# A change to a kernel

A Trainium2 kernel in Tile. Each change is traced through the code before it is run; then its result is given, and at the end why.

## The inputs

From the reference program:

~~~python
D_MODEL = 1024
BATCH = 1
SEQ = 512
DEPTH = 1
DEC_BATCH = 8
DEC_SEQ = 1
PAST_LEN = 4096
PAGE_SIZE = 128
M_HEADS = 4
M_HEAD_DIM = 128
M_WIDTH = M_HEADS * M_HEAD_DIM
M_CONV = 4
M_CHUNK = 64
N_HEADS = 8
N_KV_HEADS = 2
N_GROUP = N_HEADS // N_KV_HEADS
N_HEAD_DIM = 64
N_WIDTH = N_HEADS * N_HEAD_DIM
N_KV_WIDTH = 2 * N_KV_HEADS * N_HEAD_DIM
CMP_BLOCK = 32
CMP_STRIDE = 16
SLC_BLOCK = 64
N_SELECT = 16
WINDOW = 512
WIN_QBLOCK = 128
SEL_QBLOCK = 32
ATTN_SCALE = N_HEAD_DIM ** -0.5
REL_BUCKETS = 32
REL_MAX_DIST = 128
PEER_HEADS = 8
PEER_KEYS = 128
PEER_EXPERTS = PEER_KEYS * PEER_KEYS
PEER_QDIM = 256
PEER_TOPK = 16
PEER_TOKEN_BLOCK = 128
DN_ALPHA = (2 * DEPTH) ** 0.25
DN_BETA = (8 * DEPTH) ** -0.25
LN_EPS = 1e-5
NEG = -1e30
FORCE_SCORE = 1e4
IN_WIDTHS = (M_WIDTH, M_WIDTH, M_WIDTH, M_HEADS, M_HEADS, N_WIDTH, N_KV_WIDTH, N_KV_WIDTH, N_KV_WIDTH, 3 * N_HEADS, D_MODEL, D_MODEL)
IN_DIM = sum(IN_WIDTHS)
_first_inputs = setup_inputs
~~~

The reference program's inputs, by name, type and shape:

~~~text
x_prompt: float32 [1, 512, 1024]
x_sample: float32 [8, 1, 1024]
cache_cmp_kv: float32 [1, 320, 128, 2, 2, 64]
cache_slc_kv: float32 [1, 320, 128, 2, 2, 64]
page_table: int32 [8, 32]
state_win_kv: float32 [1, 8, 512, 2, 2, 64]
state_mlstm_C: float32 [1, 8, 4, 128, 128]
state_mlstm_n: float32 [1, 8, 4, 128]
state_mlstm_m: float32 [1, 8, 4]
state_mlstm_conv: float32 [1, 8, 3, 512]
w_in: float32 [1, 1024, 4896]
m_conv_w: float32 [1, 4, 512]
m_conv_b: float32 [1, 512]
m_wq: float32 [1, 4, 128, 128]
m_wk: float32 [1, 4, 128, 128]
m_gate_bias: float32 [1, 2, 4]
m_norm_g: float32 [1, 512]
cmp_pe: float32 [1, 2, 32, 64]
cmp_w1: float32 [1, 2, 2048, 64]
cmp_w2: float32 [1, 2, 64, 64]
rel_bias: float32 [32, 8]
w_up_m: float32 [1, 512, 1024]
w_up_n: float32 [1, 512, 1024]
w_out: float32 [1, 1024, 1024]
ln1_g: float32 [1, 1024]
ln1_b: float32 [1, 1024]
ln2_g: float32 [1, 1024]
ln2_b: float32 [1, 1024]
peer_wq: float32 [1, 1024, 2048]
peer_subkeys: float32 [1, 2, 128, 128]
peer_u: float32 [1, 16384, 1024]
peer_v: float32 [1, 16384, 1024]
~~~

## The kernel

This version passes the check below. Parts that the changes do not touch are left out, as marked.

~~~python
import math
from contextlib import ExitStack
import numpy as np
import concourse.bass as bass
import concourse.tile as tile
from concourse import mybir
F32 = mybir.dt.float32
FR = mybir.dt.float32r
I32 = mybir.dt.int32
U32 = mybir.dt.uint32
AF = mybir.ActivationFunctionType
OP = mybir.AluOpType
AX = mybir.AxisListType
PSUM = bass.MemoryType.PSUM
NT = 4
TP = 512
TS = 8
TA = TP + TS
HT = TA // 2
T0 = 128
TR = TA - T0
NEG = -1e30
NL, NR = 6, 3
# ... lines 24 to 30 stand in the diff
LN_EPS = 1e-5
ALPHA = 2.0 ** 0.25
KSC = 128 ** -0.5
def body(tc, I, O):
    nc = tc.nc
    V, A, T, G, S = nc.vector, nc.scalar, nc.tensor, nc.gpsimd, nc.sync
    def pool(stack, name, bufs=1, side="left"):
        return stack.enter_context(tc.tile_pool(name=name, bufs=bufs, side=side, reuse_waits="tile"))
    es = ExitStack()
    cst = pool(es, "cst")
    sm = pool(es, "sm", 3)
    dr = es.enter_context(tc.tile_pool(name="dr", bufs=1, space=bass.MemoryType.DRAM))
    banks, act = {}, {}
    def psum(stack, name, **n):
        banks.clear()
# ... lines 46 to 51 stand in the diff
    def copy(i, out, in_, scale=None):
        if i % 2 == 0:
            A.activation(out, in_, AF.Copy, scale=1.0 if scale is None else scale)
        elif scale is None:
            V.tensor_copy(out, in_)
        else:
            V.tensor_scalar(out, in_, scale, None, op0=OP.mult)
    def split(hi, lo, raw, gps=False):
        A.activation(hi, raw, AF.Copy)
        (G if gps else V).tensor_tensor(lo, raw, hi.bitcast(F32), op=OP.subtract)
    def gelu2(out, x, t):
        A.activation(t, x, AF.Square, scale=math.sqrt(0.044715))
        V.scalar_tensor_tensor(t, t, 1.0, x, op0=OP.add, op1=OP.mult)
        A.activation(t, t, AF.Tanh, scale=math.sqrt(2.0 / math.pi))
        V.scalar_tensor_tensor(out, t, 1.0, x, op0=OP.add, op1=OP.mult)
    ct = cst.tile([128, CONST_ARR.shape[1]], F32, name="consts")
    A.dma_start(ct, I["consts"])
    cc = {name: ct[0:p, o:o + n] for name, (p, o, n) in CONSTS.items()}
    ident = cc["ident"]
    ones = cst.tile([128, 128], F32, name="ones")
    V.memset(ones, 1.0)
    nhalf = cst.tile([128, 32], F32, name="nhalf")
    V.memset(nhalf, -0.5)
    gb = cst.tile([4, 2], F32, name="gb")
    A.dma_start(gb, I["gate_bias"])
    cwb = cst.tile([128, 4, 5], F32, name="cwb")
    A.dma_start(cwb, I["conv_wb"])
    esR = ExitStack()
    resA = pool(esR, "resA")
    mT = resA.tile([128, 4, TA], F32, name="mT")
    nT = resA.tile([128, 4, TA], F32, name="nT")
    x0 = resA.tile([128, 1024], F32, name="x0")
    esQ = ExitStack()
    resB = pool(esQ, "resB", 1, "right")
    esM = ExitStack()
    ap_ = pool(esM, "samp", 1, "right")
    qT = resB.tile([128, 4, TA], F32, name="qT")
    gsig = resB.tile([128, 5, 24], F32, name="gsig")
    esB = ExitStack()
    mp = pool(esB, "mp", 1, "right")
    esK = ExitStack()
    kp = pool(esK, "kp", 1, "right")
    esX = ExitStack()
    xp = pool(esX, "xp", 1, "right")
    esA = ExitStack()
    ring = pool(esA, "ring", 2, "right")
    def chunk(src, n=256):
        raw = ring.tile([128, 8, n], F32, name="wraw")
        S.dma_start(raw, src)
        hi = ring.tile([128, 8, n], FR, name="whi")
        lo = ring.tile([128, 8, n], FR, name="wlo")
        split(hi, lo, raw)
        return hi, lo
    turn = [0]
    def feat(w, x, o, m):
        turn[0] += 1
        q = [(pm, pt)[turn[0] % 2]() for a in range(2)]
# ... lines 109 to 114 left out
    def tok(w, x, j):
        turn[0] += 1
        q = (pm, pt)[turn[0] % 2]()
# ... lines 118 to 123 left out
    X = [xp.tile([128, 8, TA], FR, name="x" + n) for n in ("hi", "lo")]
    esT = ExitStack()
    xr = pool(esT, "xr", 4, "right")
    raws = []
    for c in range(0, 8, 2):
        raw = xr.tile([128, 2, TA], F32, name="xraw")
        S.dma_start(raw, I["xT"][:, c:c + 2])
        raws.append(raw)
    for c in range(8):
        split(X[0][:, c], X[1][:, c], raws[c // 2][:, c % 2])
    esT.close()
# ... lines 135 to 147 left out
    def queries1():
        for c in range(2):
            w = chunk(I["w_main"][9 + c])
            for m in range(2):
                for a, q in enumerate(feat(w, X, m * 128, 128)):
                    copy(a, half(qT[:, 2 * c + m], a), q, -0.125)
                yield
    for _ in queries1():
        pass
    w = chunk(I["w_misc"], 88)
    for a, q in enumerate(feat(w, X, 0, 88)):
# ... lines 159 to 161 left out
    q = pt()
# ... lines 163 to 170 left out
    for a in range(2):
        for g in range(2):
            src = qT[g * 64:g * 64 + 64, :, TP:].rearrange("p (k i) b -> p k i b", k=2)
            for k in range(2):
                copy(k, qs[a * 64:a * 64 + 64, :, k, g::2].rearrange("p b i -> p i b"), src[:, k], -1.0)
    q = pd()
# ... lines 177 to 187 left out
    q = pd()
# ... lines 189 to 192 left out
    V.tensor_reduce(g3, t3, axis=AX.X, op=OP.add)
    esT = ExitStack()
    lt = pool(esT, "lt", 2, "right")
# ... lines 196 to 201 left out
    for o, n in ((0, 512), (512, 386)):
        oh = lt.tile([33, 512], F32, name="oh")
        A.dma_start(oh[:, :n], I["oneh_s"][:, o:o + n])
        q = pd()
# ... lines 206 to 211 left out
    ln = lt.tile([8, 640], F32, name="ln", bufs=1)
    for o, n in ((0, 512), (512, 128)):
        oh = lt.tile([33, 512], F32, name="oh")
        A.dma_start(oh[0:33, :n], I["oneh_p"][:, o:o + n])
        q = pd()
# ... lines 217 to 224 left out
    q = pd()
# ... lines 226 to 233 left out
    def project():
        for c in range(2):
            w = chunk(I["w_main"][c])
            for m in range(2):
                for a, q in enumerate(feat(w, X, m * 128, 128)):
                    copy(a, half(uT[:, 2 * c + m, 3:], a), q)
                yield
        for c in range(2):
            w = chunk(I["w_main"][2 + c])
            for j in range(5):
                q = tok(w, X, j)
                copy(j, vt[:q.shape[0], j, 2 * c:2 * c + 2, :128], q.rearrange("p (a b) -> p a b", a=2))
                yield
        for c in range(2):
            w = chunk(I["w_main"][4 + c])
            for j in range(5):
                q = tok(w, X, j)
# ... lines 251 to 254 left out
        for c in range(3):
            w = chunk(I["w_main"][6 + c])
            for j in range(5):
                q = tok(w, X, j)
# ... lines 259 to 266 left out
    def softmax_rows(sc, n):
        mx = sm.tile([64, 1], F32, name="mx1")
        su = sm.tile([64, 1], F32, name="su1")
        V.tensor_reduce(mx, sc[:, :n], axis=AX.X, op=OP.max, negate=True)
# ... lines 271 to 274 left out
    def new_value(acc, sc_col, br, first):
        pb = sm.tile([64, TS], F32, name="pb")
        V.tensor_scalar(pb, cc["maskb"], sc_col, None, op0=OP.mult)
        q = pd()
# ... lines 279 to 281 left out
        T.matmul(acc[:, 0:64], kv[br][0:TS, 4, 128:256], pn, start=first, stop=True, skip_group_check=True)
    def add_out(acc, dst, first=False):
        for k in range(2):
            o = dst[:, :, k]
            p = acc[k * 64:k * 64 + 64, 0:64].rearrange("p (b k g) -> p b k g", b=TS, k=2)[:, :, k]
            if first:
# ... lines 288 to 293 left out
    def compress(bs):
        for b in bs:
            q2 = [pc(), ebank()]
            for g in range(4):
                pg = cw.tile([128, 2048], F32, name="pg", bufs=2).rearrange("p (i a b c d) -> p i a b c d", i=8, a=8, b=2, c=2)
# ... lines 299 to 312 left out
            for c in range(2):
                qv = q2[c].rearrange("p (h n) -> p h n", h=2)
                t0 = cw.tile([64, 512], F32, name="hs", bufs=2).rearrange("p (h n) -> p h n", h=2)
# ... lines 316 to 319 left out
                q = pd()
# ... lines 321 to 330 left out
    def weave(main, *fill):
        due = [0.0] * len(fill)
        for _ in main:
            for i, (g, r) in enumerate(fill):
                due[i] += r
                while due[i] >= 1:
                    due[i] -= 1
                    next(g, 0)
    def chain(*gs):
        for g in gs:
            yield from g
    esT.close()
    for _ in project():
        pass
    esA.close()
    esX.close()
    pcp = pool(esK, "pcp", 1, "right")
    def prompt_compress():
        XT = pcp.tile([128, 2, 2, 256], F32, name="XT")
        for c in range(2):
            q = pt()
# ... lines 352 to 357 left out
        for c in range(2):
            qk = pm()[:, 0:64].rearrange("p (h n) -> p h n", h=2)
# ... lines 360 to 367 left out
            q = pm()
# ... lines 369 to 377 left out
    for _ in prompt_compress():
        pass
    esK.close()
    esC = ExitStack()
    at = pool(esC, "at")
    aw = pool(esC, "aw", 2)
# ... lines 384 to 387 left out
    for br in range(2):
        q = pt()
# ... lines 390 to 394 left out
    esW = ExitStack()
# ... lines 396 to 400 left out
    prf = cw.tile([128, 256], F32, name="hs", bufs=2)
# ... lines 402 to 406 left out
    mr = pool(esB, "mr", 1, "right")
    mw = pool(esB, "mw", 1, "right")
# ... lines 409 to 436 left out
    q = pt()
# ... lines 438 to 458 left out
    q = pt()
# ... lines 460 to 462 left out
    q = pt()
# ... lines 464 to 466 left out
    q = pt()
# ... lines 468 to 474 left out
    def head(h):
        c2 = mw.tile([128, TA], F32, name="c2")
        acc = mw.tile([128, TA], F32, name="acc")
        for part, n, at in ((0, TP, lambda j: uT[:, h, j:j + TP]),
                            (TP, TS, lambda j: cs0[:, h, j] if j < 3 else uT[:, h, 3 + TP:])):
# ... lines 480 to 488 left out
        for w, dst, sc in ((mwq, mq, 0.5), (mwk, mk, 0.5 * KSC)):
            for a in range(2):
                q = pm()
# ... lines 492 to 494 left out
        q = pm()
# ... lines 496 to 498 left out
        q = pt()
# ... lines 500 to 503 left out
        pmb = pm()
        T.matmul(pmb, cc["eye4"][:, h:h + 1].to_broadcast([4, 128]), nM, start=True, stop=True)
        sw = []
        for i in range(4):
# ... lines 508 to 512 left out
            q = pm()
            T.matmul(q[:, :n], mk[:, 128 * i:128 * i + 128], mq[:, 128 * i:TP], start=True, stop=True)
            V.tensor_tensor(D, q[:, :n], D, op=OP.mult)
            sw.append(D)
            yield
        for j in range(4):
            q = pt()
# ... lines 520 to 534 left out
        q = pt()
# ... lines 536 to 549 left out
        q = pt()
# ... lines 551 to 558 left out
        for a in range(2):
            q = pm()
# ... lines 561 to 570 left out
        q = pt()
# ... lines 572 to 592 left out
        q = pt()
        for j in range(5):
# ... lines 595 to 597 left out
            if j == 4:
                copy(h, mT[:, h, 0:TP], q)
                q = pt()
            T.transpose(q[:, (j % 4) * 128:(j % 4) * 128 + m], hh[:m, j], ident[0:m, 0:m])
        V.tensor_copy(mT[:, h, TP:], q[:, 0:TS])
    def heads():
        for h in range(4):
            yield from head(h)
        S.dma_start(O["n_sT"], n0)
    def window():
        sT = wp.tile([128, 4, 64], F32, name="wsT")
        psw = pc()
        def half_window(b, c, name):
            t = wp.tile([128, 512], F32, name=name, bufs=3).rearrange("p (i c) -> p i c", i=4)
# ... lines 612 to 616 left out
        for b in range(TS):
            wk = half_window(b, 0, "kg")
            q = pd()
# ... lines 620 to 622 left out
            KT = wp.tile([128, 512], F32, name="KT", bufs=2)
# ... lines 624 to 628 left out
        q = pd()
        for i in range(4):
            T.transpose(q[0:64, i * 128:(i + 1) * 128], sT[:, i], ident)
        sc = wp.tile([64, 1025], F32, name="sc")[:, 0:513]
# ... lines 633 to 636 left out
        q = pd()
# ... lines 638 to 641 left out
        acc = pc()
# ... lines 643 to 652 left out
    def tail():
        room = cw.tile([128, 2048], F32, name="pg", bufs=2)
        q = pd()
# ... lines 656 to 661 left out
        q = pd()
# ... lines 663 to 669 left out
        V.tensor_reduce(pss, chk.rearrange("p (j c) -> p j c", c=4), axis=AX.X, op=OP.add)
# ... lines 671 to 681 left out
        q = pd()
# ... lines 683 to 685 left out
        acc = pc()
# ... lines 687 to 691 left out
        q = pd()
# ... lines 693 to 696 left out
    for br in range(2):
        kn = ap_.tile([128, TS], F32, name=f"kn{br}")
        q = pd()
        T.transpose(q[:, 0:TS], kv[br + 1][0:TS, 4, 0:128], ident[0:TS, 0:TS])
        V.tensor_copy(kn, q[:, 0:TS])
        q = pd()
# ... lines 703 to 705 left out
        V.tensor_reduce(snew[:, br:br + 1], tn, axis=AX.X, op=OP.add)
        V.tensor_tensor(snew[:, br:br + 1], snew[:, br:br + 1], lines[:, 897:898], op=OP.add)
    def prompt_tiles(js):
        for j in js:
            tk = slice(j * 128, j * 128 + 128)
            nw = 8 * j + 7
            acc = po()
            q = pm()
# ... lines 714 to 721 left out
            V.tensor_reduce(mx, s_, axis=AX.X, op=OP.min)
# ... lines 723 to 725 left out
            V.tensor_reduce(su, s_, axis=AX.X, op=OP.add)
            V.tensor_scalar(su, su, 1e-30, None, op0=OP.max)
            V.reciprocal(su, su)
            V.tensor_tensor(su, su, gsig[:, j, 0:8], op=OP.mult)
            if j == 0:
                V.tensor_scalar(su, su, cc["rowok"], None, op0=OP.mult)
            V.tensor_tensor(s_, s_, su[:, :, None].to_broadcast([128, 8, nw]), op=OP.mult)
            pT = aw.tile([32, 8, 128], F32, name="pTc", bufs=1)
            for a in range(2):
                q = pt()
                for h in range(4):
                    T.transpose(q[0:nw, h * 128:(h + 1) * 128], sc[:, 4 * a + h, 0:nw], ident)
                copy(a, pT[0:nw, 4 * a:4 * a + 4], q[0:nw].rearrange("p (h t) -> p h t", h=4))
            for a in range(2):
                T.matmul(acc[a * 64:a * 64 + 64], vc[0:nw, a], pT[0:nw, 4 * a:4 * a + 4].rearrange("p h t -> p (h t)"),
                         start=True, stop=False, skip_group_check=True)
            yield
            W = 128 * (j + 1)
            for h in range(8):
                b0 = (h % 2) * 64
                a = h // 4
                for br in range(2):
                    q = pm()
                    T.matmul(q[:, :W], qT[b0:b0 + 64, h // 2, tk], Kd[b0:b0 + 64, br, a, :W], start=True, stop=True)
                    sc = aw.tile([128, 512], F32, name="sc", bufs=3)
                    m2 = sm.tile([128, 2], F32, name="m2")
                    V.tensor_tensor_reduce(sc[:, :W], q[:, :W], Bm[:, h, 512 - W:], 1.0, 3e38, OP.add, OP.min, m2[:, 0:1])
                    A.activation(sc[:, :W], sc[:, :W], AF.Exp, bias=m2[:, 0:1], scale=-1.0, accum_out=m2[:, 1:2])
                    V.tensor_scalar(m2[:, 1:2], m2[:, 1:2], 1e-30, None, op0=OP.max)
                    V.reciprocal(m2[:, 1:2], m2[:, 1:2])
                    V.tensor_scalar(sc[:, :W], sc[:, :W], m2[:, 1:2], gsig[:, j, 8 * br + 8 + h:8 * br + 9 + h], op0=OP.mult, op1=OP.mult)
                    q = pt()
                    for i in range(j + 1):
                        T.transpose(q[:, i * 128:(i + 1) * 128], sc[:, i * 128:(i + 1) * 128], ident)
                    pT = aw.tile([128, 512], F32, name="pT")
                    copy(br, pT[:, :W], q[:, :W])
                    for i in range(j + 1):
                        T.matmul(acc[a * 64:a * 64 + 64, (h % 4) * 128:(h % 4) * 128 + 128], kv[br + 1][:, i, 128 + a * 64:192 + a * 64],
                                 pT[:, i * 128:(i + 1) * 128], start=False, stop=br == 1 and i == j, skip_group_check=True)
                    yield
            for a in range(2):
                for b in range(2):
                    copy(b, nT[b * 64:b * 64 + 64, 2 * a:2 * a + 2, tk],
                         acc[a * 64:a * 64 + 64].rearrange("p (i b t) -> p i b t", i=2, b=2)[:, :, b])
            act[f"tile{j}"] = True
    tiles = prompt_tiles(range(4))
# ... lines 772 to 783 stand in the diff
            t = scratch[0:16, at[0] - n:at[0]]
            return t if dtype == F32 else t.bitcast(dtype)
        ptf = small(32)
        pti = small(32, I32)
        t = I["page_table"]
        S.dma_start(pti, bass.AP(tensor=t.tensor, offset=t.offset, ap=[[32, 8], [0, 2], [1, 32]]))
        V.tensor_copy(ptf, pti)
        clf = small(16)
        V.tensor_scalar(clf, self_, 63.0, None, op0=OP.min)
        cli = small(16, I32)
        V.tensor_copy(cli, clf)
        hlf = small(16, I32)
        V.tensor_scalar(hlf, cli, 1, None, op0=OP.bitwise_and)
        V.tensor_scalar(cli, cli, 1, None, op0=OP.logical_shift_right)
        hff = small(16)
        V.tensor_copy(hff, hlf)
        V.tensor_copy(clf, cli)
        eq = small(512).rearrange("p (a b) -> p a b", a=16)
        V.tensor_tensor(eq, clf[:, :, None].to_broadcast([16, 16, 32]), cc["iota"][0:16, None, 0:32].to_broadcast([16, 16, 32]), op=OP.is_equal)
        V.tensor_tensor(eq, eq, ptf[:, None, :].to_broadcast([16, 16, 32]), op=OP.mult)
        row = small(16)
        V.tensor_reduce(row, eq, axis=AX.X, op=OP.add)
        V.tensor_scalar(row, row, 32.0, cc["h16"], op0=OP.mult, op1=OP.add)
        V.scalar_tensor_tensor(row, hff, 8.0, row, op0=OP.mult, op1=OP.add)
        rowx = small(128).rearrange("p (a b) -> p a b", a=16)
        V.tensor_tensor(rowx, row[:, :, None].to_broadcast([16, 16, 8]), cc["iota"][0:16, None, 0:8].to_broadcast([16, 16, 8]), op=OP.add)
        q = pd()
        T.transpose(q[:, 0:16], rowx.rearrange("p s t -> p (s t)"), ident[0:16, 0:16])
        V.tensor_copy(ridx, q[:, 0:16])
    def selected():
        sp = wp
        q = pd()
        T.matmul(q[0:64, 0:16], cc["selGT"], self_, start=True, stop=True)
        e62 = sp.tile([64, 16], F32, name="e62")
        V.tensor_scalar(e62, q[0:64, 0:16], 62.0, None, op0=OP.is_equal)
        sb = sp.tile([64, 8, 16, 8], F32, name="sb")
        dl = sp.tile([64, 64], F32, name="dl")
        V.tensor_scalar(dl, lines[:, 768:832], lines[:, 896:897], None, op0=OP.subtract)
        for t in range(8):
            V.tensor_tensor(sb[:, t], e62[:, :, None].to_broadcast([64, 16, 8]), dl[:, None, t * 8:t * 8 + 8].to_broadcast([64, 16, 8]), op=OP.mult)
        V.tensor_scalar(sb, sb, lines[:, 896:897], None, op0=OP.add)
        V.tensor_copy(sb[:, :, 1], lines[:, 832:896].rearrange("p (t g) -> p t g", t=8))
        V.memset(sb[:, :, 2], NEG)
        psw = pc()
        for bk in range(16):
            b, k = divmod(bk, 2)
            kg = sp.tile([128, 512], F32, name="kg", bufs=3)
# ... lines 831 to 833 left out
            q = pd()
            for i in range(4):
                T.transpose(q[:, i * 128:(i + 1) * 128], kg[:, i * 128:(i + 1) * 128], ident)
            KT = sp.tile([128, 512], F32, name="KT", bufs=2)
# ... lines 838 to 844 left out
        for a in range(2):
            q = pd()
            for i in range(4):
                T.transpose(q[0:64, i * 128:(i + 1) * 128], sT[:, 4 * a + i], ident)
            V.tensor_tensor(sc[:, a * 512:(a + 1) * 512], q[0:64], sb[:, 4 * a:4 * a + 4].rearrange("p t s g -> p (t s g)"), op=OP.add)
# ... lines 850 to 852 left out
        q = pd()
# ... lines 854 to 856 left out
        acc = pc()
        for bk in range(16):
            b, k = divmod(bk, 2)
            vg = sp.tile([128, 512], F32, name="vg", bufs=3)
# ... lines 861 to 868 left out
        acc = pc()
# ... lines 870 to 899 left out
    def choose(pw, s, m, H, ctag="cand"):
# ... lines 901 to 920 left out
        for p, (op, arg) in enumerate(((OP.logical_shift_right, 4), (OP.bitwise_and, 15))):
            V.tensor_scalar(cj[:m, :H], ci[:m, :H], arg, None, op0=op)
            V.tensor_copy(cf[:m, :H], cj[:m, :H])
            V.tensor_tensor(cand[:m, :H], cf[:m, :H, :, None].to_broadcast([m, H, 16, 16]), io, op=OP.is_equal)
            V.tensor_tensor(cand[:m, :H], cand[:m, :H], iif[:m, :H, p, None, :].to_broadcast([m, H, 16, 16]), op=OP.mult)
            V.tensor_reduce(ef[:m, p, :H], cand[:m, :H], axis=AX.X, op=OP.add)
            yield 5.0
        ga = pw.tile([128, 8, 16], F32, name="ga")
        V.tensor_tensor(ga[:m, :H], sc[:m, :H], sc[:m, :H, 0:1].to_broadcast([m, H, 16]), op=OP.subtract)
        A.activation(sc[:m, :H], ga[:m, :H], AF.Exp)
        su = pw.tile([128, 8], F32, name="tsu")
        V.tensor_reduce(su[:m, :H], sc[:m, :H], axis=AX.X, op=OP.add)
        V.reciprocal(su[:m, :H], su[:m, :H])
        V.tensor_tensor(ga[:m, :H], sc[:m, :H], su[:m, :H, None].to_broadcast([m, H, 16]), op=OP.mult)
        return ef, ga
    def ids(ef, ga, m, H, name):
        e2 = resA.tile([128, 16 * H], I32, name="ei" + name)
        g2 = resA.tile([128, 16 * H], F32, name="ga" + name)
        V.scalar_tensor_tensor(ef[:m, 0, :H], ef[:m, 0, :H], 128.0, ef[:m, 1, :H], op0=OP.mult, op1=OP.add)
        V.tensor_copy(e2[:m].rearrange("p (h k) -> p h k", h=H), ef[:m, 0, :H])
        V.tensor_copy(g2[:m].rearrange("p (h k) -> p h k", h=H), ga[:m, :H])
        return e2, g2
    def experts(ei, ga, x, m, n):
        def rows(table, use):
            due = []
            for i in range(n):
                r = ep.tile([128, 1024], F32, name="row", bufs=NR)
                G.indirect_dma_start(out=r[:m], out_offset=None, in_=I[table], in_offset=bass.IndirectOffsetOnAxis(ap=ei[:m, i:i + 1], axis=0))
                due.append((i, r))
                if len(due) == NR:
                    tc.keep_in_program_order(use(*due.pop(0)))
                yield
            for a in due:
                tc.keep_in_program_order(use(*a))
                yield
        at = resA.tile([128, 128], F32, name="at")
        def dot(i, r):
            junk = ep.tile([128, 1024], F32, name="acc")
            return V.scalar_tensor_tensor(junk[:m], r[:m], 1.0, x, op0=OP.mult, op1=OP.mult, accum_out=at[:m, i:i + 1])
        yield from rows("peer_u", dot)
        A.activation(at[:m, :n], at[:m, :n], AF.Gelu_apprx_tanh)
        V.tensor_tensor(at[:m, :n], at[:m, :n], ga[:m, :n], op=OP.mult)
        acc = ep.tile([128, 1024], F32, name="acc")
        def add(i, r):
            if i == 0:
                return V.tensor_scalar(acc[:m], r[:m], at[:m, 0:1], None, op0=OP.mult)
            return V.scalar_tensor_tensor(acc[:m], r[:m], at[:m, i:i + 1], acc[:m], op0=OP.mult, op1=OP.add)
# ... lines 968 to 983 stand in the diff
                    T.matmul(q, x[:, xi, 4 * a + k], w[wi][:, k], start=first and k == 0 and n == 0, stop=last and k == 3 and n == 2)
        def two(name):
            return e1.tile([128, 2, 8, 128], FR, name=name)
        xs = two("ex")
        raw = e1.tile([128, 8, 128], F32, name="emi")
        S.dma_start(raw, I["xT"][:, :, 0:T0])
        split(xs[:, 0], xs[:, 1], raw, True)
        S.dma_start(x0, I["x"][0:T0])
        yield
# ... lines 993 to 1007 stand in the diff
        mi = two("emi")
# ... lines 1009 to 1020 stand in the diff
            yield
        g1 = e1.tile([128, 2, 1024], F32, name="emo")
# ... lines 1023 to 1029 stand in the diff
            t = x0[:, c * 256:(c + 1) * 256]
            V.scalar_tensor_tensor(t, t, 2 * ALPHA, q, op0=OP.mult, op1=OP.add)
        layer_norm(x0, 128, g1[:, 0], g1[:, 1], 4 * LN_EPS)
# ... lines 1033 to 1039 stand in the diff
        yield
        qP = e1.tile([128, 16, 128], F32, name="emi")
# ... lines 1042 to 1061 stand in the diff
            yield
        esD.close()
        s0.append(s)
    s0 = []
    def choose0():
        ef, ga = yield from choose(ec, s0[0].rearrange("p (h c) k -> p h c k", c=2), 128, 8, "s")
# ... lines 1068 to 1077 stand in the diff
            v = lambda t: t.rearrange("p (k n) -> p k n", k=4)
            src = w[:, 4 * c:4 * c + 4]
        else:
            v = lambda t: t.rearrange("p (k n) -> p k n", k=8)
            src = w[c // 2][:, :, c % 2 * 128:c % 2 * 128 + 128]
        S.dma_start(v(raw), src)
        hi, lo = out or [ring.tile([128, 1024], FR, name="w" + x, bufs=3) for x in ("hi", "lo")]
        split(hi, lo, raw)
        return v(hi), v(lo)
    def featR(w, x, ks=range(8)):
        q = fbank()[:, 0:TR]
        for i, k in enumerate(ks):
            for ai, (wi, xi) in enumerate(((0, 0), (0, 1), (1, 0))):
                T.matmul(q, w[wi][:, k], x[xi][:, k], start=i == 0 and ai == 0, stop=i == len(ks) - 1 and ai == 2)
        return q
    def gate(c):
        ths.append([])
        for i in range(2):
            t = ring.tile([128, TR], F32, name=f"th{i}", bufs=NTH)
# ... lines 1097 to 1130 stand in the diff
        acc = yield from experts(*todo[0], x0, 128, 128)
        while "ln2" not in act:
            yield
        finish(0, [acc[:, 0:512], acc[:, 512:]], 128, O["y_p"][0:T0], acc)
        yield
        acc = yield from experts(*todo[1], act["xrep"], 64, 16)
        q = [pc(), pc()]
        for i in range(2):
# ... lines 1139 to 1164 stand in the diff
    fbank = pm
    MO = [mf.tile([128, 8, TR], FR, name="mo" + n) for n in ("h", "l")]
    for k in range(8):
        split(MO[0][:, k], MO[1][:, k], (mT[:, k] if k < 4 else nT[:, k - 4])[:, T0:])
    x1 = x1p.tile([128, 4, 1024], F32, name="x1")
    S.dma_start(x1[:, 0:3], I["x"][T0:TP].rearrange("(j p) d -> p j d", p=128))
    S.dma_start(x1[0:TS, 3], I["x"][TP:])
    MI = [mf.tile([128, 8, TR], FR, name="mi" + n) for n in ("h", "l")]
    XN = []
    def up(c):
        w = cut(I["w_up"], c)
        for i in range(2):
            t = ths[c][i]
            V.scalar_tensor_tensor(t, t, 1.0, featR(w, MO, range(4 * i, 4 * i + 4)), op0=OP.add, op1=OP.mult)
        V.tensor_tensor(ths[c][0], ths[c][0], ths[c][1], op=OP.add)
        split(MI[0][:, c], MI[1][:, c], ths[c][0])
        yield
    def rest():
        for c in range(8):
            yield from up(c)
            if c + NTH < 8:
                yield from gate(c + NTH)
        g1, b1 = bcast(mf, "ln1_g"), bcast(mf, "ln1_b")
        XN[:] = [mx_.tile([128, 8, TR], FR, name="x" + n) for n in ("hi", "lo")]
        b6 = mf.tile([128, 4, 2, 6], F32, name="lb")
        def out(j, c, w):
            m = 128 if j < 4 else TS
            q = pm()[:m, :256]
            for k in range(8):
                for ai, (xi, wi) in enumerate(((0, 0), (1, 0), (0, 1))):
                    T.matmul(q, MI[xi][:, k, j * 128 - T0:j * 128 - T0 + m], w[k // 4][wi][:, k % 4],
                             start=k == 0 and ai == 0, stop=k == 7 and ai == 2)
            t = x1[:m, j - 1, c * 256:(c + 1) * 256]
            V.scalar_tensor_tensor(t, t, 2 * ALPHA, q, op0=OP.mult, op1=OP.add)
        for c in range(2):
            w = [cut(I["w_out"][c], a, True) for a in range(2)]
            for j in range(1, 5):
                out(j, c, w)
                yield
        w2 = [cut(I["w_out"][2], a, True) for a in range(2)]
        hold = [mf.tile([128, 8, TR], FR, name="mo" + n).rearrange("p k n -> p (k n)") for n in ("h", "l")]
        w3 = [cut(I["w_out"][3], a, True, [t[:, a * 1024:(a + 1) * 1024] for t in hold]) for a in range(2)]
        for j in range(1, 5):
            m = 128 if j < 4 else TS
            V.bn_stats(b6[:m, j - 1, 0], x1[:m, j - 1, 0:512])
        for j in (4, 1, 2, 3):
            out(j, 2, w2)
            yield
            out(j, 3, w3)
            m = 128 if j < 4 else TS
            x = x1[:m, j - 1]
            V.bn_stats(b6[:m, j - 1, 1], x[:, 512:])
            normed(x, b6[:, j - 1], m, 4 * LN_EPS)
            o = j * 128 - T0
            for a in range(2):
                h = slice(a * 512, a * 512 + 512)
                V.tensor_tensor(x[:, h], x[:, h], g1[:m, h], op=OP.mult)
                V.tensor_tensor(x[:, h], x[:, h], b1[:m, h], op=OP.add)
                q = pt()
                for k in range(4):
                    T.transpose(q[:, k * m:(k + 1) * m], x[:, (4 * a + k) * 128:(4 * a + k + 1) * 128], ident[0:m, 0:m])
# ... lines 1226 to 1231 stand in the diff
    esG = ExitStack()
    qp = pool(esG, "qp", 1, "right")
    qP = qp.tile([128, 16, TR], F32, name="qP")
    skT = qp.tile([128, 2, 128], F32, name="skT")
    S.dma_start(skT, I["skT"])
    def queries():
        for c in range(8):
            for m in range(2):
                copy(m, qP[:, 2 * c + m], featR(cut(I["w_pq"], 2 * c + m), XN))
                yield
    weave(queries(), (gen, RQ))
    esA.close()
    esC = ExitStack()
    pw = pool(esC, "pw")
    def scores(j):
        m = 128 if j < 4 else TS
        s = pw.tile([128, 16, 128], F32, name="s")
        for c in range(4):
            q = pm()
            for i in range(4):
                hp = 4 * c + i
                T.matmul(q[:m, i * 128:(i + 1) * 128], qP[:, hp, j * 128 - T0:j * 128 - T0 + m], skT[:, hp % 2], start=True, stop=True)
            copy(0, s[:m, 4 * c:4 * c + 4], q[:m].rearrange("p (i k) -> p i k", i=4))
        return s
    ND = TP - T0
    gd = dr.tile([16, 128, ND, 8], F32, name="gd")
    ad = dr.tile([NS, 128, ND], F32, name="ad")
    def spread(j, ef, ga):
        kT = []
        for i, t in enumerate((ef[:, 0], ef[:, 1], ga)):
            q = pt()
            T.transpose(q[:, 0:128], t.rearrange("p h k -> p (h k)"), ident)
            d = pw.tile([128, 128], F32, name=f"kT{i}")
            copy(i, d, q[:, 0:128])
            kT.append(d)
        for n0 in range(0, 128, 16):
            st = pw.tile([128, 16, 16, 8], F32, name="st", bufs=2)
            for n1 in range(n0, n0 + 16, 4):
                q = pm()
                a4 = pw.tile([128, 4, 128], F32, name="a4", bufs=2)
                V.tensor_tensor(a4, cc["iota"][:, None, :].to_broadcast([128, 4, 128]),
                                kT[1][:, n1:n1 + 4, None].to_broadcast([128, 4, 128]), op=OP.is_equal)
                for n in range(n1, n1 + 4):
                    b1 = pw.tile([128, 128], F32, name="b1", bufs=8)
                    V.tensor_scalar(b1, cc["iota"], kT[0][:, n:n + 1], kT[2][:, n:n + 1], op0=OP.is_equal, op1=OP.mult)
                    T.matmul(q[:, (n - n1) * 128:(n - n1 + 1) * 128], a4[:, n - n1], b1, start=True, stop=True)
# ... lines 1278 to 1280 left out
            S.dma_start(gd[:, :, j * 128 + n0 - T0:j * 128 + n0 - T0 + 16].rearrange("g p n a -> p g n a"), st)
    def stage_a(i):
        raw = yp.tile([128, 8, 128], F32, name="uraw", bufs=2)
        S.dma_start(raw, I["peer_uT"][i])
        hi = yp.tile([128, 8, 128], FR, name="uhi", bufs=3)
        lo = yp.tile([128, 8, 128], FR, name="ulo", bufs=3)
        split(hi, lo, raw)
        q = pc()
        for k in range(8):
            for n, (w, x) in enumerate(((hi, XN[0]), (hi, XN[1]), (lo, XN[0]))):
                T.matmul(q[:, :ND], w[:, k], x[:, k, 0:ND], start=k == 0 and n == 0, stop=k == 7 and n == 2)
        g = yp.tile([128, ND], F32, name="act", bufs=NL)
# ... lines 1293 to 1297 left out
    def stage_b(i):
# ... lines 1299 to 1302 left out
        raw = bp.tile([128, 1024], F32, name="vraw", bufs=4)
        S.dma_start(raw, I["peer_v"][i * 128:(i + 1) * 128])
        v = [bp.tile([128, 1024], FR, name="v" + x) for x in ("hi", "lo")]
        split(v[0], v[1], raw)
        if i < NS:
            w = bp.tile([128, ND], F32, name="wl", bufs=4)
            S.dma_start(w, ad[i])
        else:
            w = act.pop(i)
        V.tensor_tensor(w, w, act["g"][:, :, i % 8], op=OP.mult)
        W = [bp.tile([128, ND], FR, name="w" + x) for x in ("hi", "lo")]
        split(W[0], W[1], w)
# ... lines 1315 to 1319 left out
    def finish(j, acc, m, out, y=None):
        if y is None:
            y = ep.tile([128, 1024], F32, name="row", bufs=NR)
# ... lines 1323 to 1327 left out
    def pick():
        for j in (4, 1, 2, 3):
            s = scores(j)
            if j < 4:
                ef, ga = yield from choose(pw, s.rearrange("p (h c) k -> p h c k", c=2), 128, 8)
                yield 0.0
                yield from spread(j, ef, ga)
            else:
# ... lines 1336 to 1339 left out
                todo.append(ids(*(yield from choose(pw, s64, 64, 1)), 64, 1, "s"))
    xrep = yp.tile([64, 1024], F32, name="xrep", bufs=1)
    for i in range(2):
        q = pc()
# ... lines 1344 to 1347 left out
    for c in pick():
        us += c
        ug += c
        while ug > CGG:
            ug -= CGG
            next(gen, 0)
# ... lines 1354 to 1357 left out
    esC.close()
    esG.close()
    esB = ExitStack()
# ... lines 1361 to 1363 left out
    accs = [[(pm if 2 * t + h < 4 else pt)() for h in range(2)] for t in range(ND // 128)]
    while na < NS:
# ... lines 1366 to 1368 left out
    for i in range(128):
# ... lines 1370 to 1374 left out
        while us > CG:
            us -= CG
            next(gen, 0)
    for _ in gen:
        pass
    for j in range(1, 4):
        finish(j, accs[j - 1], 128, O["y_p"][j * 128:(j + 1) * 128])
    esB.close()
    esY.close()
    esP.close()
    esE.close()
    esR.close()
    esS.close()
    es.close()
# ... lines 1389 to 1428 left out
def prep(inputs):
# ... lines 1430 to 1433 left out
    d["xT"] = x.T.reshape(8, 128, TA).transpose(1, 0, 2)
# ... lines 1435 to 1466 left out
    pc = i["cache_cmp_kv"][0]
    n = pc.shape[0]
    d["cmp_pool"] = pc.reshape(n, 8, 8, 2, 2, 2, 64).transpose(0, 3, 6, 2, 4, 5, 1).reshape(n, 128, 256)
# ... lines 1470 to 1482 left out
def kernel(**inputs):
    import concourse.bacc as _bacc
    from concourse.bass_utils import run_bass_kernel_spmd as _run
# ... lines 1486 to 1503 left out
~~~

## The check

Each version is built for the chip and then run in the instruction-level simulator with its race detector on. The run must end, and the outputs must be finite and agree with the reference within bounds. A version can fail by a data race, a semaphore race, a deadlock, NaN or inf, wrong values, a read of memory that it has not written, or a refusal by the build. The simulator fills memory that was never written with NaN and refuses most reads of bytes that still belong to an earlier tile. Tile gives a tile its slot at its first write; tiles of one tag take their slots in the order in which the code first writes them, while other ready work may be reordered; a deadlock over slots is found when the kernel is built.

## Change 1, to the kernel above

~~~diff
--- before.py
+++ after.py
@@ -24,7 +24,7 @@
 NS = 120
 CA, CG, CGG = 2.1, 1.1, 3
 R2B, R2T = 2.0, 1.5
-RE, RS, RG, RC = 3, 0.7, 0.1, 0.6
+RS, RG = 1.0, 0.2
 RW, RQ = 1.8, 1.6
 NSP = 4
 NTH = 5
@@ -46,6 +46,12 @@
         banks.update(n, pool=stack.enter_context(tc.tile_pool(name=name, bufs=1, space=PSUM, reuse_waits="tile")))
     def bank(tag):
         return lambda: banks["pool"].tile([128, 512], F32, name=tag, bufs=banks[tag])
+    def cycle(*of):
+        of = list(of)
+        def take():
+            of.append(of.pop(0))
+            return of[-1]()
+        return take
     pm, pt, pc, pd, po, ebank = (bank(n) for n in ("pm", "pt", "pc", "pd", "po", "pe"))
     esS = ExitStack()
     psum(esS, "ps", pm=2, po=1, pt=2, pc=1, pd=1, pe=1)
@@ -772,12 +778,12 @@
     cgen = chain(compress(range(TS)), tail())
     weave(heads(), (cgen, R2B), (tiles, R2T))
     weave(cgen, (tiles, R2T / R2B))
-    while "tile0" not in act:
-        next(tiles)
+    for _ in tiles:
+        pass
     esB.close()
     esW.close()
     def rows_of_blocks():
-        scratch = ec.tile([128, 2048], F32, name="s")
+        scratch = wp.tile([64, 8, 16, 8], F32, name="sb").rearrange("p a b c -> p (a b c)")
         at = [0]
         def small(n, dtype=F32):
             at[0] += n
@@ -968,16 +974,12 @@
         yield from rows("peer_v", add)
         return acc
     def early():
+        tbank = cycle(ebank, po)
         esD = ExitStack()
-        e2 = pool(esD, "e2", 2)
         e1 = pool(esD, "e1")
         def pieces(src):
             for a in range(2):
-                raw = e2.tile([128, 4, 256], F32, name="wraw")
-                S.dma_start(raw, src[:, 4 * a:4 * a + 4])
-                w = [e2.tile([128, 4, 256], FR, name="w" + x) for x in ("hi", "lo")]
-                split(*w, raw)
-                yield a, w
+                yield a, cut(src, a, True)
         def part(q, a, w, x, first, last):
             for k in range(4):
                 for n, (xi, wi) in enumerate(((0, 0), (1, 0), (0, 1))):
@@ -993,15 +995,13 @@
         th = []
         for c in range(4):
             for i in range(2):
-                q = ebank()[:, 0:256]
+                q = tbank()[:, 0:256]
                 for a, w in pieces(I["w_main"][11 + 4 * i + c]):
                     part(q, a, w, xs, a == 0, a == 1)
                     yield
-                t = e2.tile([128, 256], F32, name=f"eth{i}", bufs=4)
+                t = e1.tile([128, 256], F32, name=f"eth{i}", bufs=4)
                 A.activation(t, q, AF.Tanh, scale=0.5)
                 th.append(t)
-        while "tile0" not in act:
-            yield
         mo = two("emo")
         for i, t in enumerate((mT, nT)):
             split(mo[:, 0, 4 * i:4 * i + 4], mo[:, 1, 4 * i:4 * i + 4], t[:, :, 0:T0])
@@ -1009,12 +1009,12 @@
         for c in range(4):
             t0, t1 = th[2 * c:2 * c + 2]
             for a, w in pieces(I["w_up"][c]):
-                q = ebank()[:, 0:256]
+                q = tbank()[:, 0:256]
                 part(q, a, w, mo, True, True)
                 V.scalar_tensor_tensor(th[2 * c + a], th[2 * c + a], 1.0, q, op0=OP.add, op1=OP.mult)
                 yield
             G.tensor_tensor(t0, t0, t1, op=OP.add)
-            q = ebank()
+            q = tbank()
             for m in range(2):
                 T.transpose(q[:, m * 128:(m + 1) * 128], t0[:, m * 128:(m + 1) * 128], ident)
             split(mi[:, 0, 2 * c:2 * c + 2], mi[:, 1, 2 * c:2 * c + 2], q[:, 0:256].rearrange("p (m t) -> p m t", m=2))
@@ -1023,7 +1023,7 @@
         for i, n in enumerate(("ln1_g", "ln1_b")):
             S.dma_start(g1[:, i], I[n].partition_broadcast(128))
         for c in range(4):
-            q = ebank()[:, 0:256]
+            q = tbank()[:, 0:256]
             for a, w in pieces(I["w_out"][c]):
                 part(q, a, w, mi, a == 0, a == 1)
                 yield
@@ -1033,7 +1033,7 @@
         yield
         xs = two("ex")
         for a in range(2):
-            q = ebank()
+            q = tbank()
             for k in range(4):
                 T.transpose(q[:, k * 128:(k + 1) * 128], x0[:, (4 * a + k) * 128:(4 * a + k + 1) * 128], ident)
             split(xs[:, 0, 4 * a:4 * a + 4], xs[:, 1, 4 * a:4 * a + 4], q.rearrange("p (k n) -> p k n", k=4))
@@ -1042,20 +1042,20 @@
         skT = e1.tile([128, 2, 128], F32, name="eskT")
         S.dma_start(skT, I["skT"])
         for c in range(8):
-            q = ebank()[:, 0:256]
+            q = tbank()[:, 0:256]
             for a, w in pieces(I["w_pq"][c]):
                 part(q, a, w, xs, a == 0, a == 1)
                 yield
-            t = e2.tile([128, 256], F32, name=f"eth{c % 2}", bufs=4)
+            t = e1.tile([128, 256], F32, name=f"eth{c % 2}", bufs=4)
             copy(c, t, q)
-            q = ebank()
+            q = tbank()
             for m in range(2):
                 T.transpose(q[:, m * 128:(m + 1) * 128], t[:, m * 128:(m + 1) * 128], ident)
             copy(c + 1, qP[:, 2 * c:2 * c + 2], q[:, 0:256].rearrange("p (m t) -> p m t", m=2))
         yield
         s = ec.tile([128, 16, 128], F32, name="s")
         for c in range(4):
-            q = ebank()
+            q = tbank()
             for i in range(4):
                 T.matmul(q[:, i * 128:(i + 1) * 128], qP[:, 4 * c + i], skT[:, i % 2], start=True, stop=True)
             copy(0, s[:, 4 * c:4 * c + 4], q.rearrange("p (i k) -> p i k", i=4))
@@ -1068,10 +1068,7 @@
         todo.append(ids(ef, ga, 128, 8, "0"))
     X, ths = [], []
     esA = ExitStack()
-    free = [ebank, pc, pd]
-    def fbank():
-        free.append(free.pop(0))
-        return free[-1]()
+    fbank = cycle(pm, pt)
     def cut(w, c, halves=False, out=None):
         raw = ring.tile([128, 1024], F32, name="wraw", bufs=3)
         if halves:
@@ -1097,34 +1094,6 @@
             A.activation(t, featR(cut(I["w_main"][11 + 4 * i:15 + 4 * i], c), X), AF.Tanh, scale=0.5)
             ths[c].append(t)
             yield
-    def late():
-        nonlocal ep, mx_, ring
-        yield from early()
-        for _ in tiles:
-            pass
-        esC.close()
-        for _ in sgen:
-            pass
-        ep = pool(esE, "ep")
-        mx_ = pool(esE, "mix")
-        ring = pool(esA, "ringm")
-        X[:] = [mx_.tile([128, 8, TR], FR, name="x" + n) for n in ("hi", "lo")]
-        for c in range(0, 8, 2):
-            raw = ring.tile([128, 1024], F32, name="wraw", bufs=3)[:, 0:2 * TR].rearrange("p (a n) -> p a n", a=2)
-            S.dma_start(raw, I["xT"][:, c:c + 2, T0:])
-            split(X[0][:, c:c + 2], X[1][:, c:c + 2], raw)
-        yield
-        g = chain(*(gate(c) for c in range(NTH)))
-        due = 0
-        for _ in choose0():
-            due += RC
-            if due >= 1:
-                due -= 1
-                next(g, 0)
-            yield
-        yield from g
-    ep = mx_ = None
-    esE = ExitStack()
     def gathered():
         while not todo:
             yield
@@ -1139,26 +1108,39 @@
             T.matmul(q[i][0:TS], cc["maskb"], acc[0:64, i * 512:(i + 1) * 512], start=True, stop=True)
         finish(4, [a[0:TS] for a in q], TS, O["y_s"])
     todo = []
-    gen = gathered()
+    gen = chain(choose0(), gathered())
     def samples():
         rows_of_blocks()
         yield from window()
         yield from selected()
-        esL.close()
+    esC.close()
+    esE = ExitStack()
+    mx_ = pool(esE, "mix")
+    ring = pool(esA, "ringm")
     esK = ExitStack()
-    ec = pool(esK, "ec", 1, "right")
+    ec = pool(esK, "ec")
     esL = ExitStack()
     wp = pool(esL, "wp", 1, "right")
-    first, sgen = late(), samples()
-    weave(tiles, (first, RE), (sgen, RS), (gen, RG))
-    weave(first, (sgen, RS / RE), (gen, RG / RE))
-    esK.close()
+    X[:] = [mx_.tile([128, 8, TR], FR, name="x" + n) for n in ("hi", "lo")]
+    for c in range(0, 8, 2):
+        raw = ring.tile([128, 1024], F32, name="wraw", bufs=3)[:, 0:2 * TR].rearrange("p (a n) -> p a n", a=2)
+        S.dma_start(raw, I["xT"][:, c:c + 2, T0:])
+        split(X[0][:, c:c + 2], X[1][:, c:c + 2], raw)
+    sgen = samples()
+    g = chain(*(gate(c) for c in range(NTH)))
+    weave(early(), (sgen, RS), (g, RG))
+    for _ in sgen:
+        pass
+    for _ in g:
+        pass
+    esL.close()
     esM.close()
     esQ.close()
     esS.close()
     esS = ExitStack()
     psum(esS, "ps2", pm=4, pt=2, pc=2)
     esP = ExitStack()
+    ep = pool(esP, "ep", 1, "right")
     x1p = pool(esP, "x1p", 1, "right")
     esF = ExitStack()
     mf = pool(esF, "mixf", 1, "right")
@@ -1226,6 +1208,7 @@
                 split(XN[0][:, 4 * a:4 * a + 4, o:o + m], XN[1][:, 4 * a:4 * a + 4, o:o + m], q[:, 0:4 * m].rearrange("p (k n) -> p k n", k=4))
             yield
     weave(rest(), (gen, RW))
+    esK.close()
     esF.close()
     esY = ExitStack()
     yp = pool(esY, "yp", 2, "right")
~~~

### Trace

1. The hunks in order.
- Constants: RE, RS, RG, RC become RS = 1.0 and RG = 0.2.
- `cycle` is new: it rotates bank functions.
- Before `esB.close()`, `tiles` is drained instead of run only to tile0.
- `rows_of_blocks` scratch moves from `ec` tag "s" (2048 columns) to `wp` tag "sb" (64 partitions, 1024 columns).
- `early`: pool `e2` goes. Weights come from `cut(src, a, True)` in `ring`, the `eth` tiles move to `e1`, banks come from `cycle(ebank, po)`, and the wait for tile0 goes.
- `fbank` becomes `cycle(pm, pt)`.
- `late` goes. `ep`, `mx_` and `ring` are made in the body; `gen` becomes `chain(choose0(), gathered())`.
- `esC` closes early, `ec` moves to the left side, `ep` to the right, and `esK` closes after `rest()`.

2. Names. Removed `late` held `nonlocal ep, mx_, ring`. Now `mx_ = pool(esE, "mix")` and `ring = pool(esA, "ringm")` run before `weave(early(), ...)`, and `ep` is bound before `weave(rest(), (gen, RW))`. Can anything touch `ep` sooner? `experts` and `finish` use it, and both run only inside `gen`, which the first weave does not advance. `layer_norm` is left out, but in the old code it ran while `ep` was None. `s0[0]` is evaluated when `choose0` is first advanced, after `early` has appended. `X` is filled before `g` starts. The names hold.

3. Pool stacks. On the left after `esC.close()`: cst, sm, resA, mix, ringm, ec, then e1 on the first step of `early`. `esD.close()` removes e1 from the top. On the right: resB, samp, wp, closed by `esL`, `esM`, `esQ` in that order; then ep, x1p, mixf. `esK.close()` takes ec off the top of the left, above ringm, and `esA` and later `esE` follow. Last in, first out throughout.

4. Does `esC.close()` free something still needed? `tiles` is drained first, so `at` and `aw` lose their user. In the old code `esC.close()` was followed by `for _ in sgen`, so late parts of `samples` already ran after it; early parts may not have. `qs` is filled and `lines` is read before, respectively apart from, anything `aw` supplies, and `kn` is in `ap_`. The allocations of `self_`, `snew` and `ridx` are left out; no printed line puts them in `at`.

5. `scratch`. The calls to `small` sum to 32, 32, 16, 16, 16, 16, 512, 16, 128 = 784 columns, below 1024. The partitions are 0:16 of 64. Views are 4-byte, so the int32 bitcasts stay aligned. `selected` later takes `sb` of the same tag and shape with one slot. Is there a cycle? The last read of scratch is the transpose of `rowx`, issued in `rows_of_blocks` before `window`; nothing in it waits on `sb`. The slot frees, and every column read was written by its own small tile.

6. `cut(src, a, True)`. `src = w[:, 4*c:4*c+4]` is [128, 4, 256], and `v(raw)` views 1024 columns as k=4, n=256. For a=0, k=0 `part` reads `w[wi][:, 0]` with 256 columns; for a=1, k=3 it pairs with `x[:, xi, 7]`. These are the old shapes.

7. Ring slots. Tags wraw, whi, wlo have three slots, shared by `early` and `gate`. A trip of `early` issues cut, then 12 matmuls, then yields; a trip of `gate` issues cut, 24 matmuls, an activation, then yields. Each trip contains all the reads of its own weights, so the fourth allocation waits on reads already written in program order. th0 and th1 have NTH = 5 slots each and five gates run first; the sixth gate follows `up(0)`, which consumes ths[0]. No loop of waits appears.

8. PSUM. The pool has pm 2, po 1, pt 2, pc 1, pd 1, pe 1 = 8 banks. `early` alternates pe and po, `gate` uses pm and pt, `samples` uses pc and pd; `tiles`, the old user of po, is finished. First trip: q on po holds both pieces across a yield, with the other users on other banks. Middle trip in the w_up loop: a=0 and a=1 take one bank each, then the transpose takes the next, whose last reader was the V instruction already issued. Last trip: scores use two banks in turn. Could a stale accumulation bit in po leak in? `start=first and k == 0 and n == 0` heads each group; the Trainium skill's PSUM page says such a first matmul clears the bits and overwrites.

9. Accumulation order for w_main and w_out: `a == 0` starts and `a == 1` stops in the same q, with foreign matmuls between in other banks only. The zero regions are not shared.

10. The `eth` tiles: tags eth0 and eth1, four slots each; th holds 4 + 4. The w_pq loop reuses them after the w_up loop has read them for the last time. The removed wait on tile0 was only a Python-time wait; nT[:, :, 0:128] is written by the drained `tiles`, and mT by `heads`, drained in its weave. Tile tracks both.

11. Does `choose0` end before `esK.close()`? `rest` yields 8 (up) + 6 (three gates of two) + 8 + 8 = 30 times, so `gen` is advanced 54 times. The yields of `choose` are partly left out; the old RC = 0.6 against ten gate steps points to a couple of dozen. After it, `ids` copies into resA, so `experts` needs nothing from ec. `experts` starts later than before, but the final `for _ in gen` drains it, and todo[1] still comes from `pick`.

12. Space in `rest()`. Known bytes: resA 22400, mix 25088, ringm 36864 + 15680 = 52544, ep 16384, x1p 16384, mixf 25088 + 25088 + 8192 + 192 = 58560, together 191360. With s of ec, 8192, it is 199552 against about 212992, leaving 13440 for cst, sm and the `choose` tiles. `choose` tiles such as ef 1024, ga 512 and their peers come to some 6 KiB. The width of `CONST_ARR` is left out, so the sum is tight and cannot be finished.

13. Space in the first weave. mix + ringm + e1 (24576 + 1024 + 8192 = 33792) = 111424. This replaces e1 25600, e2 32768 and the esC pools, of which Kd, Bm and the aw tiles print as roughly 41 KiB. Growth is about 12 KiB, and the sizes of resB and samp are not printed. No overflow follows from the lines.

14. Weighing. No ordering fault is found: each rearranged loop issues the reads of its own weights before the next allocation of weights, and the `eth` and th tiles have the slots counted above. The remaining risk is a refusal for space in step 12 or 13. The riskiest new access is the reuse of po by `early`, closed by `for _ in tiles: pass` and the start flags. The forecast is that the version passes.

Verdict before the run: it passes the check (chance of passing: 72 in 100).

### Result

The version passed the check.

## Why change 1 passed

A near version produced NaN or inf:

~~~text
output 0 (1, 512, 1024): relative error nan (under 2e-2 is asked for); farthest at (0, 0, 0): nan for -10.62181568145752; 131072 of 524288 elements are not finite
output 1 (8, 1, 1024): relative error nan (under 2e-2 is asked for); farthest at (0, 0, 0): nan for 3.9046905040740967; 8192 of 8192 elements are not finite
output 2 (1, 1, 512, 2, 2, 64): relative error 4.303e-07 (under 2e-2 is asked for); farthest at (0, 0, 429, 0, 0, 16): 2.0219919681549072 for 2.0219955444335938
output 3 (1, 8, 1, 2, 2, 64): relative error 4.314e-07 (under 2e-2 is asked for); farthest at (0, 4, 0, 0, 0, 20): -2.8988430500030518 for -2.89884090423584
[cut]
~~~

From that version to this one (the hunks that bear on the fault; 10 others are left out):

~~~diff
--- before.py
+++ after.py
@@ -1105,5 +1109,5 @@
         finish(4, [a[0:TS] for a in q], TS, O["y_s"])
     todo = []
-    gen = gathered()
+    gen = chain(choose0(), gathered())
     def samples():
         rows_of_blocks()
@@ -1204,5 +1208,5 @@
                 split(XN[0][:, 4 * a:4 * a + 4, o:o + m], XN[1][:, 4 * a:4 * a + 4, o:o + m], q[:, 0:4 * m].rearrange("p (k n) -> p k n", k=4))
             yield
-    weave(rest(), (chain(choose0(), gen), RW))
+    weave(rest(), (gen, RW))
     esK.close()
     esF.close()
~~~

The change could most easily have broken where the lifetime of `gen` is decided. `gen = chain(choose0(), gathered())` binds the whole chain to a name, so it survives `weave(rest(), (gen, RW))`; `weave(queries(), (gen, RQ))`, the later `next(gen, 0)` calls and `for _ in gen` resume it.

The near version had `gen = gathered()` and `weave(rest(), (chain(choose0(), gen), RW))`. Nothing but that call holds the chain. When `weave` returns, Python discards the suspended chain and closes it, and the close passes through `yield from g` into `gen`. Every later `next(gen, 0)` returns 0 and the final loop is empty, so `finish(0, ...)` and `finish(4, ...)` are never issued.

The message fits: output 0 has 131072 = 128 × 1024 bad elements, the rows `O["y_p"][0:T0]`; output 1 has 8192 = 8 × 1024, all of `O["y_s"]`. Output memory never written reads as NaN. The deciding rule is Python's closing of a delegated generator, seen in the code; the message gives the counts and does not name the cause. The 10 other hunks that separate the versions are not printed; the two printed ones account for every row that is not finite.

On a chip. No chip run of this version is shown, and a pass in the simulator leaves that open.

The trace in hindsight. Step 11 comes nearest: it sees that "the final `for _ in gen` drains it", which is what keeps the outputs written, but does not ask whether `gen` survives the weave. Step 14 names po's reuse as the riskiest access; the real risk was `gen`'s lifetime. Recounted and right: 784 columns, 8 banks, 30 yields, 54 advances, 191360 and 111424 bytes. Two statements are false, though neither changes the outcome. Step 2 says that `experts` and `finish` run only inside `gen`, but the body also calls `finish(j, accs[j - 1], ...)` after `for _ in gen`, long after `ep` is bound. Step 8 puts the first `q` of `early` on po, but `cycle(ebank, po)` moves `ebank` to the end and calls it, so the first `q` is on pe and the second on po. Steps 4, 11, 12 and 13 rest partly on left-out lines; the 41 KiB of step 13 includes `Kd` and `Bm`, whose allocations are not printed, and "a couple of dozen" is a guess. The pass settles the space doubts of steps 12 and 13. The near run supports step 11: `gen` could be closed through the chain only after `choose0()` had ended within that weave.

To carry over. When a change wraps a generator that later code resumes in `chain` or `yield from`, check that the wrapper itself is kept under a name, since dropping it while it is suspended inside the inner generator closes that generator and silently removes the instructions it had still to issue.
